# A change to a kernel

A Trainium2 kernel in Tile. Each change is traced through the code before it is run; then its result is given, and at the end why.

## The inputs

From the reference program:

~~~python
D_MODEL = 1024
BATCH = 1
SEQ = 256
DEPTH = 1
CHUNK = 64
MEM_LEN = 256
POOL_GROUPS = 4
POOL_WIDTH = 512
POOL_GROUP_DIM = POOL_WIDTH // POOL_GROUPS
POOL_WINDOWS = (2, 4, 8, 16)
CONV_WIDTH = 512
DW_WIDTH = 31
ATTN_HEADS = 4
ATTN_HEAD_DIM = 128
ATTN_WIDTH = ATTN_HEADS * ATTN_HEAD_DIM
N_BRANCH = 3
COL_POOL = POOL_WIDTH
COL_CONV = COL_POOL + 2 * CONV_WIDTH
COL_Q = COL_CONV + ATTN_WIDTH
IN_COLS = COL_Q + N_BRANCH * D_MODEL
N_EXPERTS = 32
TOP_K = 4
D_FF = D_MODEL
SWIGLU_LIMIT = 7.0
SWIGLU_ALPHA = 1.702
MOE_BLOCK = 256
LN_EPS = 1e-5
DEEPNORM_ALPHA = (2.0 * DEPTH) ** 0.25
DEEPNORM_BETA = (8.0 * DEPTH) ** -0.25
kernel_name = "hybrid_pool_conv_memattn_moe_deepnorm"
_first_inputs = setup_inputs
_narrow_inputs = setup_inputs
~~~

The reference program's inputs, by name, type and shape:

~~~text
x: float32 [1, 256, 1024]
mem: float32 [1, 256, 1024]
mem_ln_g: float32 [1024]
mem_ln_b: float32 [1024]
w_in: float32 [1, 1024, 5120]
b_in: float32 [1, 5120]
pool_w: float32 [1, 4, 128, 128]
pool_scale: float32 [1, 512]
pool_proj: float32 [1, 512, 1024]
conv_dw: float32 [1, 31, 512]
conv_dw_b: float32 [1, 512]
conv_ln_g: float32 [1, 512]
conv_ln_b: float32 [1, 512]
conv_pw: float32 [1, 512, 1024]
conv_pw_b: float32 [1, 1024]
w_kv: float32 [1, 1024, 1024]
attn_o: float32 [1, 512, 1024]
w_out: float32 [1, 1024, 1024]
b_out: float32 [1, 1024]
ln1_g: float32 [1, 1024]
ln1_b: float32 [1, 1024]
router_w: float32 [1, 1024, 32]
router_b: float32 [1, 32]
exp_up: float32 [1, 32, 1024, 2048]
exp_up_b: float32 [1, 32, 2048]
exp_down: float32 [1, 32, 1024, 1024]
exp_down_b: float32 [1, 32, 1024]
ln2_g: float32 [1, 1024]
ln2_b: float32 [1, 1024]
~~~

## The kernel

This version passes the check below. Parts that the changes do not touch are left out, as marked.

~~~python
from contextlib import ExitStack
import concourse.bass as bass
import concourse.tile as tile
from concourse import mybir
from concourse._compat import with_exitstack
F32 = mybir.dt.float32
F32R = mybir.dt.float32r
BF = mybir.dt.bfloat16
I32 = mybir.dt.int32
U32 = mybir.dt.uint32
AF = mybir.ActivationFunctionType
OP = mybir.AluOpType
AX = mybir.AxisListType
D = 1024
T = 256
NT = T // 128
KT = D // 128
NE = 32
TOPK = 4
FF = 1024
SLOT = 2048
RING = 19
TAPS = 31
NF = 34
NCONT = 8
AHEAD = 3
CAP = 64
EPS = 1e-5
ALPHA = 2.0 ** 0.25
LIMIT = 7.0
SWISH = 1.702
SCALE = 128 ** -0.5
V_BIN = 0
V_PSC = 40
V_DW = 44
V_DWB = V_DW + 4 * TAPS
V_CG = V_DWB + 4
V_CB = V_CG + 4
V_PWB = V_CB + 4
V_MG = V_PWB + 8
V_MB = V_MG + 8
V_L1G = V_MB + 8
V_L1B = V_L1G + 8
V_N = V_L1B + 8
@with_exitstack
def trunk(ctx: ExitStack, tc: tile.TileContext, A, out):
    nc = tc.nc
    ctx.enter_context(tc.manual_schedule())
    fix = ctx.enter_context(tc.tile_pool(name="fix", bufs=1))
    ring = ctx.enter_context(tc.tile_pool(name="ring", bufs=1))
    wk = ctx.enter_context(tc.tile_pool(name="wk", bufs=1))
    pspool = ctx.enter_context(tc.tile_pool(name="ps", bufs=1, space=bass.MemoryType.PSUM))
    banks = [0]
    def bank(shape=(128, 512)):
        banks[0] += 1
        return pspool.tile(list(shape), F32, name=f"bank{banks[0]}", tag=f"b{banks[0] % 8}")
    free = list(range(RING))
    counter = [0]
    def take(slot, dt=F32):
        counter[0] += 1
        if isinstance(slot, str):
            return wk.tile([128, SLOT], dt, name=f"r{counter[0]}", tag=slot)
        return ring.tile([128, SLOT], dt, name=f"r{counter[0]}", tag=f"r{slot}")
    def release(slot):
        if not isinstance(slot, str):
            free.append(slot)
    plan = []
    wf = A["w_front"]
    for i in range(NF):
        plan.append(("f", i))
    for e in range(NE):
        for k in range(KT):
            plan.append(("u", e, k))
        for k in range(4):
            plan.append(("d", e, k))
    loaded = {}
    pos = [0]
    def fetch(key, slot):
        t = take(slot)
        if key[0] == "f":
            nc.sync.dma_start(t, wf[key[1]])
        elif key[0] == "u":
            nc.sync.dma_start(t, A["exp_up"][key[1], key[2] * 128:(key[2] + 1) * 128, :])
        else:
            nc.sync.dma_start(
                t.rearrange("p (k n) -> p k n", k=2),
                A["exp_down"][key[1], key[2] * 256:(key[2] + 1) * 256, :].rearrange("(k p) n -> p k n", p=128))
        return t, slot
    early = {("u", 0, 0): "Y", ("u", 0, 1): "A"}
    def pump():
        while pos[0] < len(plan):
            key = plan[pos[0]]
            if key not in early and not free:
                return
            loaded[key] = fetch(key, early[key] if key in early else free.pop(0))
            pos[0] += 1
    def weight(key):
        if key not in loaded:
            pump()
        return loaded[key][0]
    def done(key):
        release(loaded.pop(key)[1])
        pump()
    held = [free.pop() for _ in range(NCONT + 2 * AHEAD)]
    cont = {}
    def hold(name, dt=F32):
        slot = held.pop(0)
        cont[name] = slot
        return take(slot, dt)
    def drop(*names):
        for n in names:
            held.append(cont.pop(n))
    def give(*names):
        for n in names:
            free.append(cont.pop(n))
        pump()
    parts_slots = [(held.pop(), held.pop()) for _ in range(AHEAD)]
    parts = {}
    def cut(hi, lo, src, eng=None):
        nc.scalar.copy(hi, src)
        (eng or nc.vector).tensor_sub(lo, src, hi.bitcast(F32))
    nextp = [1]
    def prep():
        i = nextp[0]
        nextp[0] += 1
        raw = weight(("f", i))
        hs, ls = parts_slots[i % AHEAD]
        h, l = take(hs, F32R), take(ls, F32R)
        cut(h, l, raw, nc.gpsimd if i % 4 == 3 else None)
        parts[i] = (h, l)
        done(("f", i))
    def part(i, k):
        while nextp[0] < min(i + AHEAD, NF):
            prep()
        h, l = parts.pop(i)
        return h.rearrange("p (k n) -> p k n", k=k), l.rearrange("p (k n) -> p k n", k=k)
    def mm3(ps, a, b, first, last):
        nc.tensor.matmul(ps, a[0], b[0], start=first, stop=False)
        nc.tensor.matmul(ps, a[0], b[1], start=False, stop=False)
        nc.tensor.matmul(ps, a[1], b[0], start=False, stop=last)
    xraw = hold("xT")
    xT = xraw.rearrange("p (k t) -> p k t", k=KT)
    w0 = hold("w0")
    HALF = SLOT // 2
# ... lines 145 to 151 left out
    vec = fix.tile([128, V_N], F32, name="vec")
    nc.scalar.dma_start(vec, A["vec"])
    mem = wk.tile([128, NT, D], F32, name="mem", tag="Y")
    nc.scalar.dma_start(mem, A["mem"].rearrange("(b p) d -> p b d", p=128))
    ident = fix.tile([128, 128], F32, name="ident")
    nc.scalar.dma_start(ident, A["ident"])
    tri = fix.tile([128, 128], BF, name="tri")
    ones = fix.tile([128, 128], BF, name="ones")
    sel = fix.tile([96, NE], BF, name="sel")
    onesm = fix.tile([128, 128], F32, name="onesm")
    iota_i = wk.tile([128, 4, CAP], I32, name="iota_i", tag="B")
    iota = fix.tile([128, 4, CAP], F32, name="iota")
    iota_e = fix.tile([128, NE], F32, name="iota_e")
    nc.vector.memset(onesm, 1.0 / 512)
    nc.gpsimd.iota(iota_i, pattern=[[CAP, 4], [1, CAP]], base=1, channel_multiplier=0)
    nc.gpsimd.tensor_copy(iota, iota_i)
    nc.gpsimd.memset(ones, 1.0)
    nc.gpsimd.tensor_scalar(iota_e, iota[:, 0, 0:NE], -1.0, None, op0=OP.add)
    def vcol(i):
        return vec[:, i:i + 1]
    def rsqrt_steps(y, v, t):
        nc.vector.tensor_scalar(t.bitcast(I32), v.bitcast(I32), 1, None, op0=OP.logical_shift_right)
        yield
        nc.vector.tensor_scalar(y.bitcast(I32), t.bitcast(I32), -1.0, float(0x5F3759DF), op0=OP.mult, op1=OP.add)
        yield
        for _ in range(3):
            nc.vector.tensor_mul(t, y, y)
            yield
            nc.vector.scalar_tensor_tensor(t, t, -0.5, v, op0=OP.mult, op1=OP.mult)
            yield
            nc.vector.scalar_tensor_tensor(y, t, 1.5, y, op0=OP.add, op1=OP.mult)
            yield
    def rsqrt(*a):
        for _ in rsqrt_steps(*a):
            pass
    def row_stats(srcs, name):
        st = wk.tile([128, NT, 2, 6], F32, name=name + "st")
        for b, src in enumerate(srcs):
            for n in range(2):
                nc.vector.bn_stats(st[:, b, n, :], src[:, n * 512:(n + 1) * 512])
        return finish_stats(st, name)
    def finish_stats(st, name):
        mv = wk.tile([128, NT, 2], F32, name=name + "mv")
        for b in range(NT):
            nc.vector.bn_aggr(mv[:, b, :], st[:, b])
        r = wk.tile([128, 3, NT], F32, name=name + "r")
        nc.vector.tensor_scalar(r[:, 0, :], mv[:, :, 1], EPS, None, op0=OP.add)
        rsqrt(r[:, 1, :], r[:, 0, :], r[:, 2, :])
        return [(mv[:, b, 0:1], r[:, 1, b:b + 1]) for b in range(NT)]
# ... lines 201 to 213 left out
    def pick(p, k, sl):
        return p[0][:, k, sl], p[1][:, k, sl]
    EV = slice(0, T)
    def cols_unit(i, act_parts, nk=KT, n=2):
        w = part(i, nk)
        out_ = []
        for j in range(0, n, 2):
            ps = bank((128, 2, T))
            for c in range(2):
                for k in range(nk):
                    mm3(ps[:, c, :], pick(w, k, slice((j + c) * 128, (j + c + 1) * 128)), pick(act_parts, k, EV),
                        k == 0, k == nk - 1)
            out_.append(ps)
        return out_
    def taps():
        for cs in ((0, 1), (2, 3)):
            for j in range(TAPS):
                for c in cs:
                    src = hpad[:, c, j:j + T]
                    w = vcol(V_DW + c * TAPS + j)
                    if j == 0:
                        nc.vector.tensor_scalar(acc[:, c, :], src, w, vcol(V_DWB + c), op0=OP.mult, op1=OP.add)
                    else:
                        nc.vector.scalar_tensor_tensor(acc[:, c, :], src, w, acc[:, c, :], op0=OP.mult, op1=OP.add)
                    yield
    conv_steps = taps()
    def conv(n):
        for _ in range(n):
            if next(conv_steps, "end") == "end":
                return
# ... lines 244 to 268 left out
    mraw = wk.tile([128, SLOT], F32, name="memT", tag="D")
# ... lines 270 to 272 left out
        ps = bank((128, 2, T))
# ... lines 274 to 282 left out
    x1 = fix.tile([128, NT, D], F32, name="x1")
    nc.gpsimd.dma_start(x1, A["x"].rearrange("(b p) d -> p b d", p=128))
    row = wk.tile([1, D], F32, name="row", tag="B")
    nc.gpsimd.dma_start(row, A["rows1"][:, 1])
    rw = fix.tile([128, KT, NE], F32, name="rw")
    nc.gpsimd.dma_start(rw, A["router_w"].rearrange("(k p) e -> p k e", p=128))
    rb = fix.tile([128, NE], F32, name="rb")
    nc.gpsimd.dma_start(rb, bass.AP(tensor=A["router_b"].tensor, offset=A["router_b"].offset, ap=[[0, 128], [1, NE]]))
    cons = fix.tile([128, 128 + NE], F32, name="cons")
    nc.gpsimd.dma_start(cons, A["cons"])
    bout = wk.tile([128, D], F32, name="bout", tag="A")
    nc.gpsimd.dma_start(bout, bass.AP(tensor=A["rows1"].tensor, offset=A["rows1"].offset, ap=[[0, 128], [1, D]]))
    ratio = fix.tile([128, 4, 16], F32, name="ratio")
    nc.gpsimd.dma_start(ratio, A["ratio"])
    u = hold("u")[:, :1088].rearrange("p (g t) -> p g t", g=4)
    sums = wk.tile([128, SLOT], F32, name="sums", tag="D")
# ... lines 299 to 302 left out
        ps, = cols_unit(4 + i, xs)
# ... lines 304 to 310 left out
    pw = wk.tile([128, 4, 128], F32, name="pw", tag="A")
# ... lines 312 to 316 left out
        ps, = cols_unit(6 + i, xs)
# ... lines 318 to 337 left out
    def y_parts(src, name):
        t = hold(name, F32R)
        cut(t[:, :1024], t[:, 1024:], src)
        return t[:, :1024].rearrange("p (k t) -> p k t", k=4), t[:, 1024:].rearrange("p (k t) -> p k t", k=4)
    for i in range(2):
        ps, = cols_unit(8 + i, ms)
# ... lines 344 to 346 left out
        ps = bank((128, 2, T))
# ... lines 348 to 359 left out
        ps = bank((128, 2, T))
# ... lines 361 to 367 left out
    ps = bank()
# ... lines 369 to 375 left out
    mxs = wk.tile([128, 4, 2, 2], F32, name="mxs")
    prob = hold("prob").rearrange("p (h b m) -> p h b m", h=4, b=2)
    for h in range(4):
        ps = bank((128, 2, T))
# ... lines 380 to 395 left out
    ebias = fix.tile([96, 3 * FF], BF, name="ebias")
    ebc = wk.tile([128, SLOT], F32, name="ebc", tag="D")
# ... lines 398 to 413 left out
    csn = fix.tile([128, NE], F32, name="csn")
    ps = bank()
    for k in range(KT):
        nc.tensor.matmul(ps[:, 0:NE], onesm, rw[:, k, :], start=k == 0, stop=k == KT - 1)
    nc.vector.tensor_scalar(csn, ps[:, 0:NE], 512.0, None, op0=OP.mult)
    def gates(base, idx, tile_, steps):
        for i in range(4):
            ps, = cols_unit(idx + i, xs)
            for c in range(2):
                m = 2 * i + c
                nc.scalar.activation(tile_[:, m, :], ps[:, c, :], AF.Sigmoid, bias=vcol(V_BIN + base + m))
            conv(steps)
    merged_raw = hold("merged")
    merged = merged_raw.rearrange("p (k t) -> p k t", k=KT)
    def project(idx, y, gate, first, bias, then=None):
        for j in range(2):
            for i, ps in enumerate(cols_unit(idx + j, y, 4, 4)):
# ... lines 431 to 436 left out
                else:
                    nc.vector.tensor_mul(gate[:, mm, :], ps, gate[:, mm, :])
                if not first:
                    nc.vector.tensor_add(merged[:, mm, :], merged[:, mm, :], gate[:, mm, :])
            if then:
# ... lines 442 to 447 left out
    next(bp)
    project(16, yps, merged, True, False)
    drop("yp")
    pTs = wk.tile([128, 2, 2, T], F32, name="pTs", tag="A")
    def prob_t(h):
        ps = bank((128, 2, T))
        for m in range(2):
            for b in range(NT):
                nc.tensor.transpose(ps[:, m, b * 128:(b + 1) * 128], prob[:, h, b, m * 128:(m + 1) * 128], ident)
        nc.scalar.copy(pTs[:, h % 2], ps)
    prob_t(0)
    for h in range(4):
        if h < 3:
            prob_t(h + 1)
        ps = bank((128, 2, T))
# ... lines 463 to 476 left out
    for c in range(4):
        nc.vector.tensor_sub(acc[:, c, :], acc[:, c, :], pm[:, 0, :])
        nc.scalar.activation(sq[:, c, :], acc[:, c, :], AF.Square)
    project(22, yas, ga, False, False)
    drop("ya", "g1")
    var = c1[:, 0:T]
# ... lines 483 to 485 left out
    def norm_steps():
        ps = bank((128, 2, T))
        for c in range(4):
            nc.tensor.matmul(ps[:, 0, :], onesm, sq[:, c, :], start=c == 0, stop=c == 3)
        nc.vector.tensor_scalar(var, ps[:, 0, :], EPS, None, op0=OP.add)
        yield
        yield from rsqrt_steps(rstd, var, scr)
# ... lines 493 to 496 left out
        for c in range(4):
            nc.scalar.activation(sq[:, c, :], acc[:, c, :], AF.Sigmoid, bias=vcol(V_CB + c), scale=vcol(V_CG + c))
            nc.vector.tensor_scalar(acc[:, c, :], acc[:, c, :], vcol(V_CG + c), vcol(V_CB + c), op0=OP.mult,
                                    op1=OP.add)
            yield
        for c in range(4):
# ... lines 503 to 509 left out
    row_b = wk.tile([1, D], F32, name="row_b", tag="B")
# ... lines 511 to 516 left out
    give("acc")
    gh_, gl_ = hold("gh", F32R), hold("gl", F32R)
    def merged_parts(j):
        for i in (2 * j, 2 * j + 1):
            sl = slice(i * 512, (i + 1) * 512)
            cut(gh_[:, sl], gl_[:, sl], merged_raw[:, sl])
    project(28, ycs, gc, False, True, merged_parts)
    drop("yc", "g2")
    give("merged")
    gs = (gh_.rearrange("p (k t) -> p k t", k=KT), gl_.rearrange("p (k t) -> p k t", k=KT))
    free.extend(held)
    held.clear()
    pump()
    lt = wk.tile([128, NT, 128], F32, name="lt", tag="B")
    x1T = wk.tile([128, KT, T], F32, name="x1T", tag="D")
    rt = fix.tile([128, 640], F32, name="rt")
    lg = rt[:, 0:64].rearrange("p (b e) -> p b e", b=2)
    slot = rt[:, 64:128].rearrange("p (b e) -> p b e", b=2)
    gate = rt[:, 128:192].rearrange("p (b e) -> p b e", b=2)
    maskf = rt[:, 192:256].rearrange("p (b e) -> p b e", b=2)
    hot = rt[:, 256:512].rearrange("p (b k e) -> p b k e", b=2, k=TOPK)
    top = rt[:, 512:528].rearrange("p (b k) -> p b k", b=2)
    idx = rt[:, 528:544].bitcast(U32).rearrange("p (b k) -> p b k", b=2)
    idf = rt[:, 544:552].rearrange("p (b k) -> p b k", b=2)
    w4 = rt[:, 552:560].rearrange("p (b k) -> p b k", b=2)
    sm = rt[:, 560:562]
    ng = rt[:, 562:564]
    maskb = fix.tile([128, 2, NE], BF, name="maskb")
    po = [[bank() for _ in range(2)] for _ in range(NT)]
    def w_out(w, i, b, n):
        for k in range(2):
            mm3(po[b][n], pick(gs, 2 * i + k, slice(b * 128, (b + 1) * 128)),
                pick(w, k, slice(n * 512, (n + 1) * 512)), i == 0 and k == 0, i == 3 and k == 1)
    def both(*gens):
        gens = list(gens)
        while gens:
            gens = [g for g in gens if next(g, "end") != "end"]
    st = wk.tile([128, NT, 2, 6], F32, name="l1st")
    mv = wk.tile([128, NT, 2], F32, name="l1mv")
    r1 = wk.tile([128, NT, 4], F32, name="l1r")
    def residual(b, n):
        half = x1[:, b, n * 512:(n + 1) * 512]
        nc.vector.tensor_add(half, po[b][n], half)
        nc.vector.bn_stats(st[:, b, n, :], half)
    def turn(b, i):
        ps = bank((128, 4, 128))
        for k in range(4):
            nc.tensor.transpose(ps[:, k, :], x1[:, b, (4 * i + k) * 128:(4 * i + k + 1) * 128], ident)
        nc.scalar.copy(x1T[:, 4 * i:4 * i + 4, b * 128:(b + 1) * 128], ps)
    def row_norm(b):
        nc.vector.bn_aggr(mv[:, b, :], st[:, b])
        yield
        nc.vector.tensor_scalar(r1[:, b, 0:1], mv[:, b, 1:2], EPS, None, op0=OP.add)
        yield
        yield from rsqrt_steps(r1[:, b, 1:2], r1[:, b, 0:1], r1[:, b, 2:3])
        nc.vector.scalar_tensor_tensor(r1[:, b, 3:4], mv[:, b, 0:1], -1.0, r1[:, b, 1:2], op0=OP.mult, op1=OP.mult)
        yield
        nc.vector.scalar_tensor_tensor(lg[:, b, :], csn, r1[:, b, 3:4], rb, op0=OP.mult, op1=OP.add)
    def normed(b):
        for n in range(2):
            half = x1[:, b, n * 512:(n + 1) * 512]
            nc.scalar.activation(half, half, AF.Identity, bias=r1[:, b, 3:4], scale=r1[:, b, 1:2])
    def logits(b):
        ps = bank()
        for k in range(KT):
            g = k % 4
            nc.tensor.matmul(ps[g * NE:(g + 1) * NE, 0:128], rw[:, k, :], x1T[:, k, b * 128:(b + 1) * 128],
                             start=k < 4, stop=k >= 4)
        nc.scalar.copy(lt[:, b, :], ps[:, 0:128])
        ps = bank()
        nc.tensor.matmul(ps[:, 0:NE], lt[:, b, :], cons[:, 128:], start=True, stop=True)
        return ps
    def chosen(b, ps):
        nc.vector.scalar_tensor_tensor(lg[:, b, :], ps[:, 0:NE], r1[:, b, 1:2], lg[:, b, :], op0=OP.mult, op1=OP.add)
        yield
        nc.vector.max(top[:, b, :], lg[:, b, :])
        yield
        nc.vector.max_index(idx[:, b, :], top[:, b, :], lg[:, b, :])
        yield
        nc.vector.tensor_tensor(hot[:, b], iota_e[:, None, :].to_broadcast([128, TOPK, NE]),
                                idx[:, b, 0:TOPK, None].to_broadcast([128, TOPK, NE]), op=OP.is_equal)
        yield
        with nc.allow_low_precision(reason="at most one of the four terms is 1, the others are 0"):
            nc.vector.tensor_reduce(maskb[:, b, :], hot[:, b].rearrange("p k e -> p e k"), axis=AX.X, op=OP.add)
    for i in range(2):
        w = part(30 + i, 2)
# ... lines 603 to 606 left out
    for b in range(NT):
        for n in range(2):
# ... lines 609 to 613 left out
            if (b, n) == (1, 0):
                for i in range(2):
                    turn(0, i)
    give("gh", "gl")
    for hs, ls in parts_slots:
        free.extend((hs, ls))
    pump()
    turn(1, 0)
# ... lines 622 to 624 left out
    both(row_norm(1), chosen(0, ps0))
    for b in range(NT):
        normed(b)
    ps = bank()
    nc.tensor.matmul(ps[:, 0:32], tri, maskb[:, 0, :], start=True, stop=True)
    both(chosen(1, ps1))
    nc.tensor.matmul(ps[:, 32:64], ones, maskb[:, 0, :], start=True, stop=False)
    nc.tensor.matmul(ps[:, 32:64], tri, maskb[:, 1, :], start=False, stop=True)
    nc.tensor.matmul(ps[:, 64:96], ones, maskb[:, 0, :], start=True, stop=False)
    nc.tensor.matmul(ps[:, 64:96], ones, maskb[:, 1, :], start=False, stop=True)
    nc.vector.scalar_tensor_tensor(slot, ps[:, 0:64].rearrange("p (b e) -> p b e", b=2), 1.0, maskb, op0=OP.add,
                                   op1=OP.mult)
    cnt = fix.tile([1, NE], I32, name="cnt")
    ps_r = ps
    def late_router():
        nc.vector.tensor_scalar(ng, top[:, :, 0], -1.0, None, op0=OP.mult)
        for b in range(NT):
            nc.scalar.activation(w4[:, b, :], top[:, b, 0:TOPK], AF.Exp, bias=ng[:, b:b + 1],
                                 accum_out=sm[:, b:b + 1])
        nc.vector.reciprocal(sm, sm)
        for b in range(NT):
            nc.vector.tensor_scalar(w4[:, b, :], w4[:, b, :], sm[:, b:b + 1], None, op0=OP.mult)
            nc.vector.tensor_tensor(hot[:, b], hot[:, b], w4[:, b, :, None].to_broadcast([128, TOPK, NE]), op=OP.mult)
            nc.vector.tensor_reduce(gate[:, b, :], hot[:, b].rearrange("p k e -> p e k"), axis=AX.X, op=OP.add)
    def residual_rows():
        acc_y = wk.tile([128, NT, D], F32, name="acc_y", tag="Y")
        for b in range(NT):
            nc.gpsimd.tensor_mul(acc_y[:, b, :], x1[:, b, :], gb1[:, 0, :])
            nc.gpsimd.tensor_add(acc_y[:, b, :], acc_y[:, b, :], gb1[:, 1, :])
            nc.gpsimd.tensor_scalar(acc_y[:, b, :], acc_y[:, b, :], ALPHA, 0.0, op0=OP.mult, op1=OP.add)
        return acc_y
    gd = wk.tile([128, SLOT], F32, name="gd", tag="A")
    gl = gd[:, :1024].rearrange("p (i n) -> p i n", i=2)
    dsb = gd[:, 1024:]
    xg = wk.tile([128, KT, 2, CAP], F32, name="xg", tag="B")
    wd_ = wk.tile([128, SLOT], F32, name="wd_", tag="D")
    sg = wd_[:, 0:512]
    act = wd_[:, 512:1024]
    actT = wd_[:, 1024:1536].rearrange("p (c j) -> p c j", c=4)
    gt = wd_[:, 1536:1792]
    actTo = fix.tile([128, 4, 128], F32, name="actTo")
    oh = fix.tile([128, 2, 2, CAP], F32, name="oh")
    gh = fix.tile([128, 2, 2, CAP], F32, name="gh")
    accs = []
    def hots(e):
        io = iota[:, 0, None, :].to_broadcast([128, 2, CAP])
        for b in range(NT):
            nc.vector.tensor_tensor(oh[:, b], io, slot[:, b, e:e + 2, None].to_broadcast([128, 2, CAP]),
                                    op=OP.is_equal)
    def gated(e):
        io = iota[:, 0, None, :].to_broadcast([128, 2, CAP])
        for b in range(NT):
            for s in range(2):
                nc.vector.tensor_scalar(gh[:, b, s], iota[:, 0], slot[:, b, e + s:e + s + 1],
                                        gate[:, b, e + s:e + s + 1], op0=OP.is_equal, op1=OP.mult)
    def rows_of(dst, ps, k):
        nc.scalar.activation(dst, ps, AF.Identity, bias=vcol(V_L1B + k), scale=vcol(V_L1G + k))
    def gather():
        for i in range(2):
            ps = bank((128, 4, 2 * CAP))
            for c in range(4):
                k = 4 * i + c
                for b in range(NT):
                    nc.tensor.matmul(ps[:, c, :], x1[:, b, k * 128:(k + 1) * 128], oh[:, b], start=b == 0,
                                     stop=b == 1)
            for c in range(4):
                rows_of(xg[:, 4 * i + c].rearrange("p s j -> p (s j)"), ps[:, c, :], 4 * i + c)
    def gate_t(dst):
        ps = bank()
        for b in range(NT):
            nc.tensor.transpose(ps[:, b * 128:(b + 1) * 128], gh[:, b], ident)
        nc.scalar.copy(dst, ps[:, 0:T])
    def up(e, rows, last=True):
        psg, psl = bank(), bank()
        bias = sel[:, e:e + 1].to_broadcast([96, CAP])
        outs = [(p[h * 64:h * 64 + 64], (2 * i + h) * 512) for i, p in enumerate((psg, psl)) for h in range(2)]
        for o, n in outs:
            nc.tensor.matmul(o, bias, ebias[:, n:n + 512], start=True, stop=False)
        for k in range(KT):
            w = weight(("u", e, k))
            for o, n in outs:
                nc.tensor.matmul(o, rows(k), w[:, n:n + 512], start=False, stop=k == KT - 1)
            if last:
                done(("u", e, k))
        return psg, psl
    def swiglu(psg, psl):
        nc.vector.tensor_scalar(gl[:, 0], psg, LIMIT, None, op0=OP.min)
        nc.scalar.activation(sg, gl[:, 0], AF.Sigmoid, scale=SWISH)
        nc.vector.tensor_scalar(gl[:, 1], psl, LIMIT, -LIMIT, op0=OP.min, op1=OP.max)
        nc.vector.scalar_tensor_tensor(gl[:, 1], gl[:, 1], 1.0, gl[:, 0], op0=OP.add, op1=OP.mult)
        nc.vector.tensor_mul(act, gl[:, 1], sg)
    def act_t(actT):
        ps = bank((128, 4, 128))
        for c in range(4):
            nc.tensor.transpose(ps[:, c, :], act[:, c * 128:(c + 1) * 128], ident)
        nc.scalar.copy(actT, ps)
    def down(e, actT, last=True):
        psd = bank()
        bias = sel[:, e:e + 1].to_broadcast([96, CAP])
        for h in range(2):
            nc.tensor.matmul(psd[h * 64:h * 64 + 64], bias, ebias[:, 2048 + h * 512:2560 + h * 512], start=True,
                             stop=False)
        for k in range(KT):
            w = weight(("d", e, k // 2)).rearrange("p (k n) -> p k n", k=2)
            for h in range(2):
                nc.tensor.matmul(psd[h * 64:h * 64 + 64], actT[:, k % 4, (k // 4) * 64:(k // 4) * 64 + 64],
                                 w[:, k % 2, h * 512:(h + 1) * 512], start=False, stop=k == KT - 1)
            if last and k % 2:
                done(("d", e, k // 2))
        return psd
    def add(ps, b, h):
        y = accs[0][:, b, h * 512:(h + 1) * 512]
        nc.vector.tensor_add(y, ps, y)
    def scatter():
        for b in range(NT):
            for h in range(2):
                ps = bank()
                nc.tensor.matmul(ps, gt[:, b * 128:(b + 1) * 128], dsb[:, h * 512:(h + 1) * 512], start=True,
                                 stop=True)
                add(ps, b, h)
    xo = sg.rearrange("p (k j) -> p k j", k=KT)
    def more_rows(e, blk, n):
        io = iota[:, blk, None, :].to_broadcast([128, 2, CAP])
        for b in range(NT):
            nc.vector.tensor_scalar(oh[:, b], io, slot[:, b, e:e + 1], None, op0=OP.is_equal)
        for i in range(2):
            ps = bank((128, 4, 2 * CAP))
            for c in range(4):
                k = 4 * i + c
                for b in range(NT):
                    nc.tensor.matmul(ps[:, c, :], x1[:, b, k * 128:(k + 1) * 128], oh[:, b], start=b == 0,
                                     stop=b == 1)
            for c in range(4):
                rows_of(xo[:, 4 * i + c, 0:n], ps[:, c, 0:n], 4 * i + c)
    def more_up(e, blk):
        more_rows(e, blk, CAP)
        ps2 = up(e, lambda k: xo[:, k, :], False)
        swiglu(*ps2)
        act_t(actTo)
    def more_down(e, blk):
        for b in range(NT):
            nc.vector.tensor_scalar(gh[:, b], iota[:, blk, None, :].to_broadcast([128, 2, CAP]), slot[:, b, e:e + 1],
                                    gate[:, b, e:e + 1], op0=OP.is_equal, op1=OP.mult)
        go = gl[:, 1, 0:T]
        gate_t(go)
        psd = down(e, actTo, False)
        nc.scalar.copy(gl[:, 0], psd)
        for b in range(NT):
            for h in range(2):
                ps = bank()
                nc.tensor.matmul(ps, go[h * 64:h * 64 + 64, b * 128:(b + 1) * 128], gl[h * 64:h * 64 + 64, 0],
                                 start=True, stop=True)
                add(ps, b, h)
    def few_up(e):
        more_rows(e, 1, 32)
        psu = bank()
        bias = sel[:, e:e + 1].to_broadcast([96, 32])
        for j in range(4):
            nc.tensor.matmul(psu[j * 32:j * 32 + 32], bias, ebias[:, j * 512:(j + 1) * 512], start=True, stop=False,
                             tile_position=(0, j * 32))
        for k in range(KT):
            w = weight(("u", e, k))
            for j in range(4):
                nc.tensor.matmul(psu[j * 32:j * 32 + 32], xo[:, k, 0:32], w[:, j * 512:(j + 1) * 512], start=False,
                                 stop=k == KT - 1, tile_position=(0, j * 32))
        g, l = gl[0:64, 0], gl[0:64, 1]
        nc.vector.tensor_scalar(g, psu[0:64], LIMIT, None, op0=OP.min)
        nc.scalar.activation(sg[0:64], g, AF.Sigmoid, scale=SWISH)
        nc.vector.tensor_scalar(l, psu[64:128], LIMIT, -LIMIT, op0=OP.min, op1=OP.max)
        nc.vector.scalar_tensor_tensor(l, l, 1.0, g, op0=OP.add, op1=OP.mult)
        nc.vector.tensor_mul(act[0:64], l, sg[0:64])
        ps = bank((128, 4, 64))
        for c in range(4):
            nc.tensor.transpose(ps[:, c, :], act[0:64, c * 128:(c + 1) * 128], ident[0:64, 0:64])
        nc.scalar.copy(actTo[:, :, 0:64], ps)
    def few_down(e):
        gx = act.rearrange("p (n b q) -> p n b q", n=2, b=2)
        nc.vector.memset(act, 0.0)
        io = iota[:, 1, None, 0:32].to_broadcast([128, 2, 32])
        for h in range(2):
            for b in range(NT):
                nc.vector.tensor_scalar(gx[:, h, b].rearrange("p (i n j) -> p i n j", i=2, n=2)[:, :, h, :], io,
                                        slot[:, b, e:e + 1], gate[:, b, e:e + 1], op0=OP.is_equal, op1=OP.mult)
        ps = bank((128, 2, T))
        for h in range(2):
            for b in range(NT):
                nc.tensor.transpose(ps[:, h, b * 128:(b + 1) * 128], gx[:, h, b], ident)
        go = gl[:, 1].rearrange("p (h t) -> p h t", h=2)
        nc.scalar.copy(go, ps)
        psd = bank()
        bias = sel[:, e:e + 1].to_broadcast([96, 32])
        for h in range(2):
            nc.tensor.matmul(psd[h * 32:h * 32 + 32], bias, ebias[:, 2048 + h * 512:2560 + h * 512], start=True,
                             stop=False, tile_position=(0, h * 32))
        for c in range(4):
            for i in range(2):
                k = 4 * i + c
                w = weight(("d", e, k // 2)).rearrange("p (k n) -> p k n", k=2)
                for h in range(2):
                    q = (2 * i + h) * 32
                    nc.tensor.matmul(psd[q:q + 32], actTo[:, c, i * 32:i * 32 + 32],
                                     w[:, k % 2, h * 512:(h + 1) * 512], start=i == 1 and c == 0, stop=c == 3,
                                     tile_position=(0, q))
        nc.scalar.copy(gl[:, 0], psd)
        for b in range(NT):
            for h in range(2):
                ps = bank()
                nc.tensor.matmul(ps, go[:, h, b * 128:(b + 1) * 128], gl[:, 0], start=True, stop=True)
                add(ps, b, h)
    def more(e, blk):
        more_up(e, blk)
        more_down(e, blk)
    def far(n, e):
        with tc.If(n > 2 * CAP):
            more(e, 2)
            with tc.If(n > 3 * CAP):
                more(e, 3)
    def count(e):
        return nc.values_load(cnt[0:1, e:e + 1], min_val=0, max_val=T)
    def load_ring(key):
        loaded[key] = fetch(key, free.pop(0))
    def overflow(e):
        n = count(e)
        with tc.If(n > CAP, preferred_fallthrough_block=False):
            if e == 0:
                for k in range(KT):
                    load_ring(("u", e, k))
                for k in range(4):
                    load_ring(("d", e, k))
            with tc.If(n > CAP + 32) as many:
                more(e, 1)
                far(n, e)
            with many.Else():
                few_up(e)
                few_down(e)
            if e == 0:
                for k in range(KT):
                    free.append(loaded.pop(("u", e, k))[1])
                for k in range(4):
                    free.append(loaded.pop(("d", e, k))[1])
    hots(0)
    gather()
    for e in range(NE):
        par = e % 2
        n = None
        if e == NE - 1:
            r2 = take(free.pop(0))[0:1].rearrange("p (r d) -> p r d", r=2)
            nc.scalar.dma_start(r2, A["rows2"])
            gb = take(free.pop(0)).rearrange("p (r d) -> p r d", r=2)
            for r in range(2):
                nc.gpsimd.partition_broadcast(gb[:, r, :], r2[:, r, :], channels=128)
        if e > 0:
            n = count(e)
            with tc.If(n > CAP, preferred_fallthrough_block=False):
                with tc.If(n > CAP + 32) as many:
                    far(n, e)
                    more_up(e, 1)
                with many.Else():
                    few_up(e)
            if par and e < NE - 1:
                hots(e + 1)
            elif not par:
                gated(e)
        if e == 0:
            late_router()
            gated(e)
        ps2 = up(e, lambda k: xg[:, k, par, :])
        if e == 0:
            nc.vector.tensor_copy(cnt, ps_r[0:1, 64:96])
        swiglu(*ps2)
        if e == 0:
            acc_y = residual_rows()
            accs.append(acc_y)
            give("gb1")
            act_t(actT)
            gate_t(gt)
        else:
            if par == 0:
                scatter()
                gate_t(gt)
            elif e < NE - 1:
                gather()
            act_t(actT)
        if n is not None:
            with tc.If(n > CAP, preferred_fallthrough_block=False):
                with tc.If(n > CAP + 32) as many:
                    more_down(e, 1)
                with many.Else():
                    few_down(e)
        if e == NE - 1:
            overflow(0)
            z = [[bank() for h in range(2)] for b in range(NT)]
            for b in range(NT):
                for h in range(2):
                    nc.tensor.matmul(z[b][h], ident, acc_y[:, b, h * 512:(h + 1) * 512], start=True, stop=False)
        psd = down(e, actT)
        for h in range(2):
            nc.scalar.copy(dsb[par * 64:par * 64 + 64, h * 512:(h + 1) * 512], psd[h * 64:h * 64 + 64])
    st = wk.tile([128, NT, 2, 6], F32, name="l2st")
    for b in range(NT):
        for h in range(2):
            nc.tensor.matmul(z[b][h], gt[:, b * 128:(b + 1) * 128], dsb[:, h * 512:(h + 1) * 512], start=False,
                             stop=True)
            nc.vector.bn_stats(st[:, b, h, :], z[b][h])
    for b, (m, r) in enumerate(finish_stats(st, "l2")):
        for h in range(2):
            sl = slice(h * 512, (h + 1) * 512)
            y = acc_y[:, b, sl]
            nc.vector.scalar_tensor_tensor(y, z[b][h], m, gb[:, 0, sl], op0=OP.subtract, op1=OP.mult)
            nc.vector.scalar_tensor_tensor(y, y, r, gb[:, 1, sl], op0=OP.mult, op1=OP.add)
            nc.sync.dma_start(out[b * 128:(b + 1) * 128, sl], y)
def kernel(**inputs):
    import numpy as np
    import concourse.bacc as bacc
    from concourse.bass_utils import run_bass_kernel_spmd
    I = {k: np.asarray(v) for k, v in inputs.items()}
    w_in, w_kv = I["w_in"][0], I["w_kv"][0]
    def cols(w, *starts):
        w = np.concatenate([w[:, s:s + 128] for s in starts], axis=1)
        return w.reshape(KT, 128, 256).transpose(1, 0, 2).reshape(128, SLOT)
    def krows(w):
        return [w[i * 256:(i + 1) * 256].reshape(2, 128, D).transpose(1, 0, 2).reshape(128, SLOT)
                for i in range(w.shape[0] // 256)]
    def halves(w):
        return [w[:, i * 512:(i + 1) * 512].reshape(4, 128, 512).transpose(1, 0, 2).reshape(128, SLOT)
                for i in range(2)]
    def run_of(w, base, n):
        return [cols(w, base + 256 * i, base + 256 * i + 128) for i in range(n)]
    wf = [cols(w_in, 512 + 128 * c, 1024 + 128 * c) for c in range(4)]
    wf += run_of(w_in, 0, 2) + run_of(w_in, 1536, 2) + run_of(w_kv, 0, 4)
# ... lines 955 to 958 left out
    def per_part(v):
        return v.reshape(-1, 128).T
    dw = I["conv_dw"][0].reshape(TAPS, 4, 128).transpose(2, 1, 0).reshape(128, 4 * TAPS)
    vec = np.concatenate([per_part(I["b_in"][0]), per_part(I["pool_scale"][0]), dw, per_part(I["conv_dw_b"][0]),
                          per_part(I["conv_ln_g"][0]), per_part(I["conv_ln_b"][0]), per_part(I["conv_pw_b"][0]),
                          per_part(I["mem_ln_g"]), per_part(I["mem_ln_b"]),
                          per_part(I["ln1_g"][0]), per_part(I["ln1_b"][0])], axis=1)
    eb = np.concatenate([I["exp_up_b"][0], I["exp_down_b"][0]], axis=1)
    eye = np.eye(128, dtype=np.float32)
    cons = np.zeros((128, 128 + NE), np.float32)
# ... lines 969 to 977 left out
    ins = {
# ... lines 979 to 983 left out
        "ebias": eb.reshape(NE, 6, 512).transpose(1, 0, 2).reshape(6 * NE, 512),
        "exp_up": I["exp_up"][0], "exp_down": I["exp_down"][0], "ident": eye, "cons": cons, "ratio": ratio,
    }
    nc = bacc.Bacc("TRN2", target_bir_lowering=False, num_devices=1)
    arrays, aps = {}, {}
    for name, a in ins.items():
        a = np.ascontiguousarray(a)
        arrays[f"in_{name}_dram"] = a
        aps[name] = nc.dram_tensor(f"in_{name}_dram", a.shape, mybir.dt.from_np(a.dtype), kind="ExternalInput").ap()
    out = nc.dram_tensor("out_0_dram", (T, D), F32, kind="ExternalOutput").ap()
    with tile.TileContext(nc) as tc:
        trunk(tc, aps, out)
    r = run_bass_kernel_spmd(nc, [arrays], core_ids=[0])
    return r.results[0]["out_0_dram"].reshape(1, T, D)
~~~

## The check

Each version is built for the chip and then run in the instruction-level simulator with its race detector on. The run must end, and the outputs must be finite and agree with the reference within bounds. A version can fail by a data race, a semaphore race, a deadlock, NaN or inf, wrong values, a read of memory that it has not written, or a refusal by the build. The simulator fills memory that was never written with NaN and refuses most reads of bytes that still belong to an earlier tile. Tile gives a tile its slot at its first write; tiles of one tag take their slots in the order in which the code first writes them, while other ready work may be reordered; a deadlock over slots is found when the kernel is built.

## Change 1, to the kernel above

~~~diff
--- before.py
+++ after.py
@@ -25,6 +25,7 @@
 NCONT = 8
 AHEAD = 3
 CAP = 64
+LATE = 4
 EPS = 1e-5
 ALPHA = 2.0 ** 0.25
 LIMIT = 7.0
@@ -50,10 +51,11 @@
     ring = ctx.enter_context(tc.tile_pool(name="ring", bufs=1))
     wk = ctx.enter_context(tc.tile_pool(name="wk", bufs=1))
     pspool = ctx.enter_context(tc.tile_pool(name="ps", bufs=1, space=bass.MemoryType.PSUM))
-    banks = [0]
+    banks = [0, 0]
     def bank(shape=(128, 512)):
         banks[0] += 1
-        return pspool.tile(list(shape), F32, name=f"bank{banks[0]}", tag=f"b{banks[0] % 8}")
+        banks[1] += 1
+        return pspool.tile(list(shape), F32, name=f"bank{banks[1]}", tag=f"b{banks[0] % 8}")
     free = list(range(RING))
     counter = [0]
     def take(slot, dt=F32):
@@ -68,11 +70,13 @@
     wf = A["w_front"]
     for i in range(NF):
         plan.append(("f", i))
-    for e in range(NE):
-        for k in range(KT):
-            plan.append(("u", e, k))
-        for k in range(4):
-            plan.append(("d", e, k))
+    for e in range(NE + 1):
+        if e < NE:
+            for k in range(KT):
+                plan.append(("u", e, k))
+        if e > 0:
+            for k in range(4):
+                plan.append(("d", e - 1, k))
     loaded = {}
     pos = [0]
     def fetch(key, slot):
@@ -529,18 +533,18 @@
     pump()
     lt = wk.tile([128, NT, 128], F32, name="lt", tag="B")
     x1T = wk.tile([128, KT, T], F32, name="x1T", tag="D")
-    rt = fix.tile([128, 640], F32, name="rt")
+    rt = fix.tile([128, 528], F32, name="rt")
     lg = rt[:, 0:64].rearrange("p (b e) -> p b e", b=2)
     slot = rt[:, 64:128].rearrange("p (b e) -> p b e", b=2)
     gate = rt[:, 128:192].rearrange("p (b e) -> p b e", b=2)
-    maskf = rt[:, 192:256].rearrange("p (b e) -> p b e", b=2)
-    hot = rt[:, 256:512].rearrange("p (b k e) -> p b k e", b=2, k=TOPK)
-    top = rt[:, 512:528].rearrange("p (b k) -> p b k", b=2)
-    idx = rt[:, 528:544].bitcast(U32).rearrange("p (b k) -> p b k", b=2)
-    idf = rt[:, 544:552].rearrange("p (b k) -> p b k", b=2)
-    w4 = rt[:, 552:560].rearrange("p (b k) -> p b k", b=2)
-    sm = rt[:, 560:562]
-    ng = rt[:, 562:564]
+    hot = rt[:, 192:448].rearrange("p (b k e) -> p b k e", b=2, k=TOPK)
+    top = rt[:, 448:464].rearrange("p (b k) -> p b k", b=2)
+    idx = rt[:, 464:480].bitcast(U32).rearrange("p (b k) -> p b k", b=2)
+    w4 = rt[:, 480:488].rearrange("p (b k) -> p b k", b=2)
+    sm = rt[:, 488:490]
+    ng = rt[:, 490:492]
+    over = rt[0:1, 492:492 + NE]
+    most = rt[0:1, 524:525]
     maskb = fix.tile([128, 2, NE], BF, name="maskb")
     po = [[bank() for _ in range(2)] for _ in range(NT)]
     def w_out(w, i, b, n):
@@ -634,7 +638,7 @@
     nc.tensor.matmul(ps[:, 64:96], ones, maskb[:, 1, :], start=False, stop=True)
     nc.vector.scalar_tensor_tensor(slot, ps[:, 0:64].rearrange("p (b e) -> p b e", b=2), 1.0, maskb, op0=OP.add,
                                    op1=OP.mult)
-    cnt = fix.tile([1, NE], I32, name="cnt")
+    cnt = fix.tile([1, NE + 1], I32, name="cnt")
     ps_r = ps
     def late_router():
         nc.vector.tensor_scalar(ng, top[:, :, 0], -1.0, None, op0=OP.mult)
@@ -662,9 +666,9 @@
     act = wd_[:, 512:1024]
     actT = wd_[:, 1024:1536].rearrange("p (c j) -> p c j", c=4)
     gt = wd_[:, 1536:1792]
-    actTo = fix.tile([128, 4, 128], F32, name="actTo")
+    gh = wd_[:, 1792:].rearrange("p (b s j) -> p b s j", b=2, s=2)
+    actTos = [fix.tile([128, 4, 128], F32, name=f"actTo{i}") for i in range(2)]
     oh = fix.tile([128, 2, 2, CAP], F32, name="oh")
-    gh = fix.tile([128, 2, 2, CAP], F32, name="gh")
     accs = []
     def hots(e):
         io = iota[:, 0, None, :].to_broadcast([128, 2, CAP])
@@ -760,14 +764,14 @@
         more_rows(e, blk, CAP)
         ps2 = up(e, lambda k: xo[:, k, :], False)
         swiglu(*ps2)
-        act_t(actTo)
+        act_t(actTos[e % 2])
     def more_down(e, blk):
         for b in range(NT):
             nc.vector.tensor_scalar(gh[:, b], iota[:, blk, None, :].to_broadcast([128, 2, CAP]), slot[:, b, e:e + 1],
                                     gate[:, b, e:e + 1], op0=OP.is_equal, op1=OP.mult)
         go = gl[:, 1, 0:T]
         gate_t(go)
-        psd = down(e, actTo, False)
+        psd = down(e, actTos[e % 2], False)
         nc.scalar.copy(gl[:, 0], psd)
         for b in range(NT):
             for h in range(2):
@@ -796,7 +800,7 @@
         ps = bank((128, 4, 64))
         for c in range(4):
             nc.tensor.transpose(ps[:, c, :], act[0:64, c * 128:(c + 1) * 128], ident[0:64, 0:64])
-        nc.scalar.copy(actTo[:, :, 0:64], ps)
+        nc.scalar.copy(actTos[e % 2][:, :, 0:64], ps)
     def few_down(e):
         gx = act.rearrange("p (n b q) -> p n b q", n=2, b=2)
         nc.vector.memset(act, 0.0)
@@ -822,7 +826,7 @@
                 w = weight(("d", e, k // 2)).rearrange("p (k n) -> p k n", k=2)
                 for h in range(2):
                     q = (2 * i + h) * 32
-                    nc.tensor.matmul(psd[q:q + 32], actTo[:, c, i * 32:i * 32 + 32],
+                    nc.tensor.matmul(psd[q:q + 32], actTos[e % 2][:, c, i * 32:i * 32 + 32],
                                      w[:, k % 2, h * 512:(h + 1) * 512], start=i == 1 and c == 0, stop=c == 3,
                                      tile_position=(0, q))
         nc.scalar.copy(gl[:, 0], psd)
@@ -831,42 +835,58 @@
                 ps = bank()
                 nc.tensor.matmul(ps, go[:, h, b * 128:(b + 1) * 128], gl[:, 0], start=True, stop=True)
                 add(ps, b, h)
-    def more(e, blk):
-        more_up(e, blk)
-        more_down(e, blk)
-    def far(n, e):
-        with tc.If(n > 2 * CAP):
-            more(e, 2)
-            with tc.If(n > 3 * CAP):
-                more(e, 3)
     def count(e):
         return nc.values_load(cnt[0:1, e:e + 1], min_val=0, max_val=T)
-    def load_ring(key):
-        loaded[key] = fetch(key, free.pop(0))
-    def overflow(e):
+    def arms(n, many, few):
+        with tc.If(n > CAP, preferred_fallthrough_block=False):
+            at = banks[0]
+            with tc.If(n > CAP + 32) as test:
+                many()
+            banks[0] = at
+            with test.Else():
+                few()
+        banks[0] = at
+    def extra_up(e):
+        arms(ns[e], lambda: more_up(e, 1), lambda: few_up(e))
+    def extra_down(e):
+        if e > 0:
+            arms(ns[e], lambda: more_down(e, 1), lambda: few_down(e))
+    def base(e):
+        return 2 * CAP if e else CAP
+    def rest(e):
         n = count(e)
-        with tc.If(n > CAP, preferred_fallthrough_block=False):
-            if e == 0:
-                for k in range(KT):
-                    load_ring(("u", e, k))
-                for k in range(4):
-                    load_ring(("d", e, k))
-            with tc.If(n > CAP + 32) as many:
-                more(e, 1)
-                far(n, e)
-            with many.Else():
-                few_up(e)
-                few_down(e)
-            if e == 0:
-                for k in range(KT):
-                    free.append(loaded.pop(("u", e, k))[1])
-                for k in range(4):
-                    free.append(loaded.pop(("d", e, k))[1])
+        with tc.If(n > base(e)):
+            keys = [("u", e, k) for k in range(KT)] + [("d", e, k) for k in range(4)]
+            kept = {key: loaded[key] for key in keys if key in loaded}
+            for key in keys:
+                if key not in kept:
+                    loaded[key] = fetch(key, free.pop(0))
+            def blocks(blk):
+                more_up(e, blk)
+                more_down(e, blk)
+                if blk < 3:
+                    with tc.If(n > (blk + 1) * CAP):
+                        blocks(blk + 1)
+            blocks(base(e) // CAP)
+            for key in keys:
+                if key not in kept:
+                    free.append(loaded.pop(key)[1])
+    def second(e):
+        psd = down(e, actT)
+        p = e % 2 * 64
+        for h in range(2):
+            nc.scalar.copy(dsb[p:p + 64, h * 512:(h + 1) * 512], psd[h * 64:h * 64 + 64])
     hots(0)
     gather()
+    nc.vector.tensor_copy(cnt[:, 0:NE], ps_r[0:1, 64:96])
+    nc.vector.tensor_scalar(over, ps_r[0:1, 64:96], -2.0 * CAP, 0.0, op0=OP.add, op1=OP.max)
+    nc.vector.tensor_scalar(over[:, 0:1], ps_r[0:1, 64:65], -1.0 * CAP, 0.0, op0=OP.add, op1=OP.max)
+    nc.vector.tensor_reduce(most, over, axis=AX.X, op=OP.max)
+    nc.vector.tensor_copy(cnt[:, NE:NE + 1], most)
+    late_router()
+    ns = {}
     for e in range(NE):
         par = e % 2
-        n = None
         if e == NE - 1:
             r2 = take(free.pop(0))[0:1].rearrange("p (r d) -> p r d", r=2)
             nc.scalar.dma_start(r2, A["rows2"])
@@ -874,52 +894,42 @@
             for r in range(2):
                 nc.gpsimd.partition_broadcast(gb[:, r, :], r2[:, r, :], channels=128)
         if e > 0:
-            n = count(e)
-            with tc.If(n > CAP, preferred_fallthrough_block=False):
-                with tc.If(n > CAP + 32) as many:
-                    far(n, e)
-                    more_up(e, 1)
-                with many.Else():
-                    few_up(e)
-            if par and e < NE - 1:
-                hots(e + 1)
-            elif not par:
-                gated(e)
-        if e == 0:
-            late_router()
-            gated(e)
-        ps2 = up(e, lambda k: xg[:, k, par, :])
-        if e == 0:
-            nc.vector.tensor_copy(cnt, ps_r[0:1, 64:96])
+            ns[e] = count(e)
+        if 0 < e < LATE:
+            extra_up(e)
+        if par and e < NE - 1:
+            hots(e + 1)
+        ps2 = up(e, lambda k: xg[:, k, par, :], e < LATE)
+        if par and e < NE - 1:
+            gather()
+        extra_down(e - 1)
         swiglu(*ps2)
         if e == 0:
             acc_y = residual_rows()
             accs.append(acc_y)
             give("gb1")
-            act_t(actT)
+        if par == 0:
+            gated(e)
+        if e > 0:
+            second(e - 1)
+        act_t(actT)
+        if e >= LATE:
+            extra_up(e)
+            for k in range(KT):
+                done(("u", e, k))
+        if par == 0:
+            if e > 0:
+                scatter()
             gate_t(gt)
-        else:
-            if par == 0:
-                scatter()
-                gate_t(gt)
-            elif e < NE - 1:
-                gather()
-            act_t(actT)
-        if n is not None:
-            with tc.If(n > CAP, preferred_fallthrough_block=False):
-                with tc.If(n > CAP + 32) as many:
-                    more_down(e, 1)
-                with many.Else():
-                    few_down(e)
-        if e == NE - 1:
-            overflow(0)
-            z = [[bank() for h in range(2)] for b in range(NT)]
-            for b in range(NT):
-                for h in range(2):
-                    nc.tensor.matmul(z[b][h], ident, acc_y[:, b, h * 512:(h + 1) * 512], start=True, stop=False)
-        psd = down(e, actT)
+    extra_down(NE - 1)
+    with tc.If(nc.values_load(cnt[0:1, NE:NE + 1], min_val=0, max_val=T) > 0, preferred_fallthrough_block=False):
+        for e in range(NE):
+            rest(e)
+    z = [[bank() for h in range(2)] for b in range(NT)]
+    for b in range(NT):
         for h in range(2):
-            nc.scalar.copy(dsb[par * 64:par * 64 + 64, h * 512:(h + 1) * 512], psd[h * 64:h * 64 + 64])
+            nc.tensor.matmul(z[b][h], ident, acc_y[:, b, h * 512:(h + 1) * 512], start=True, stop=False)
+    second(NE - 1)
     st = wk.tile([128, NT, 2, 6], F32, name="l2st")
     for b in range(NT):
         for h in range(2):
~~~

### Trace

1. Hunks in order.
- `LATE = 4` is added.
- `banks` becomes two counters: `banks[0]` picks the PSUM tag, `banks[1]` only names the tile.
- `plan` now orders u(e) before d(e-1), with d(31) last.
- `rt` shrinks from 640 to 528 columns. `hot`, `top`, `idx`, `w4`, `sm`, `ng` move, and `over` and `most` are new.
- `cnt` gains a column.
- `gh` moves into `wd_` (tag D), and `actTo` becomes two tiles chosen by `e % 2`.
- `far`, `more`, `overflow` and `load_ring` go. `arms`, `extra_up`, `extra_down`, `rest` and `second` come.
- Before the loop: the counts, the maximum, and `late_router()`.
- In the loop: gather and `extra_down(e - 1)` stand between `up(e)` and `swiglu`. The main down runs one expert later, and the extra up comes late for e >= 4.
- Tail: `extra_down(31)`, a guarded `rest`, then `z` and `second(31)`.

2. `rt` layout. `hot` is 192:448 (2*4*32 = 256), `top` 448:464, `idx` 464:480, `w4` 480:488, `sm` 488:490, `ng` 490:492, `over` 492:524, `most` 524:525. Nothing overlaps and 525 <= 528. The removed `maskf` and `idf` have no printed user. Closed for the printed lines.

3. Counts. `ps_r` columns 64:96 are written by the two `ones` matmuls before `hots(0)`. Only `gather` (two banks) lies between that bank and its reads, so its tag has not come round. `over` is one PSUM input with immediates, which VectorE may take. `most` reads `over` after it is written. `cnt[:, NE:NE + 1]` is written by `tensor_copy(..., most)` before its load in the tail. Closed.

4. Is `gh` in `wd_` safe? Columns 1792:2048 are 256 floats = 2*2*64, beside `gt` at 1536:1792. `x1T`, the earlier tag D tile, was last used in `logits`. `gated(e)` writes `gh` at even e, after `extra_down(e - 1)` has used it for the extra block, and `gate_t(gt)` reads it in the same trip. No clobber.

5. Space. `fix` grows by 2048 (second `actTo`), loses 1024 (`gh`) and 448 (`rt`), and gains at most 32 for `cnt`: about 608 bytes. Ring 19*8192 = 155648. Tags Y, A, D 24576 and B 4096. The printed `fix` tiles padded to 32 bytes: 896 + 512 + 256 + 256 + 64 + 512 + 1024 + 128 + 8192 + 1024 + 128 + 640 + 256 + 6144 + 128 + 2112 + 128 + 160 + 4096 + 1024 = 27680. The sum is 212000 against about 208 KiB. Small `wk` tiles on printed lines add about 400 to 550. Small tiles on left-out lines could use the rest, so this is tight and stays open.

6. Ring slots. At e = 4, u(4) holds 8 slots until after `extra_up(4)`, and d(3) holds 4 until `second(3)`. That is 12 of 19, and plan order puts u(4) then d(3) ahead of u(5). For e = 31, `r2` and `gb` take two more: 14. In the tail d(31) holds 4, leaving 13 free, and `rest(e)` needs 12, or 8 for e = 31. The ring closes.

7. SBUF scratch. `extra_up(3)` writes `actTos[1]` before `extra_down(2)` reads `actTos[0]`, so the pair separates them. For e >= 4, `extra_up(e)` overwrites `sg`, `act` and `gl` only after `act_t(actT)` has read `act`. `oh`: at e = 3 `extra_up(3)` uses it, then `hots(4)` writes it, then gather reads it. At e = 5 gather comes before `extra_up(5)`. Closed.

8. PSUM tags. Who holds a bank across the new block? `ps2 = up(e, ...)` returns `psg` and `psl`, and their readers are in `swiglu(*ps2)`, now after `gather()` and `extra_down(e - 1)`. Let `psg` be bank number n.
- Even trip, e = 2: `psg` n, `psl` n+1, no gather. `extra_down(1)`, many arm: `gate_t` n+2, `psd` n+3, four output banks n+4..n+7. Eight distinct tags, so it fits exactly. The few arm takes `ps`, `psd` and four outputs, also six; `banks[0] = at` starts it at the same point. Fits.
- e = 1: gather takes n+2 and n+3, and `extra_down(0)` returns without work because of `if e > 0`. Fits.
- e = 3: `psg` n, `psl` n+1. `if par and e < NE - 1: gather()` takes n+2 and n+3. Then `extra_down(2)` runs: `gate_t` n+4, `psd` n+5, outputs n+6, n+7, n+8, n+9. Since `tag=f"b{banks[0] % 8}"`, n+8 is the tag of `psg` and n+9 that of `psl`.

9. Does a reset help? `at = banks[0]` is taken after gather's two banks, and the resets happen only between arms and after them. Within one arm all six numbers advance. Either arm therefore reaches n+8 on its third output, (b, h) = (1, 0), and n+9 on the fourth.

10. Can `psg` be freed earlier? The pool has `bufs=1`, so the new tile's first matmul needs `psg` released, and that needs the read `tensor_scalar(gl[:, 0], psg, LIMIT, ...)` in `swiglu(3)`. That read stands after the If containing the matmul. Could reordering lift it ahead? It writes `gl[:, 0]`, which `more_down` writes by `nc.scalar.copy(gl[:, 0], psd)` and reads as the matmul's moving operand, so it must follow the If's use of `gl`. The few arm has the same `copy(gl[:, 0], psd)` and matmul on `gl[:, 0]`. The cycle is: output matmul (1, 0) waits for the release of `psg`, the release waits for `swiglu(3)`, and `swiglu(3)` waits for the If block. Both arms are built whatever the counts are, so the input data do not matter.

11. Remaining places. At odd e from 5 to 29 the same ten banks recur. At e = 31 gather is skipped and eight fit. The late `extra_up(e)` holds no outer PSUM result. In the tail `z` holds four banks and `second(31)` takes one. No further fault shows there.

12. Forecast. The slot cycle at e = 3 is certain on every schedule and is met while slots are assigned at build, before any value is computed. The open space total of step 5 is the only rival, a refusal by the build, and it is merely possible. The expected first failure is a deadlock over the PSUM tag of `psg`.

Verdict before the run: it deadlocks (chance of passing: 4 in 100).

### Result

The version deadlocked.

~~~text
DeadlockException: Deadlock detected!
Tile bank141_3586 (needed by I-3552, BassTileConditionalBlock from kernel.py::841) is waiting for a slot of tag 'b6' of pool 'ps' (bufs=1); all of that tag's slots are held by bank133_3472.
If the tiles on a line above must be live at the same time, raise bufs= for their tag or give some of them another tag.
  line 1004, in kernel: with tile.TileContext(nc) as tc:
~~~

## Trying a fix

Steps 8 to 10 found it. bank141, the third output bank of the many arm in `extra_down(2)`, lies eight names after bank133, which is `psg`, and wants its tag b6. The block I-3552 from line 841 therefore waits for `swiglu(3)`, which stands behind it. `gather()` takes two banks first, so the arm's last two outputs come round to the tags of `psg` and `psl`.

~~~diff
--- before.py
+++ after.py
@@ -901,7 +901,7 @@
             hots(e + 1)
         ps2 = up(e, lambda k: xg[:, k, par, :], e < LATE)
+        extra_down(e - 1)
         if par and e < NE - 1:
             gather()
-        extra_down(e - 1)
         swiglu(*ps2)
         if e == 0:
~~~

Each arm of `extra_down` now takes n+2 to n+7, beside `psg` and `psl`; the reset then lets `gather()` take n+2 and n+3. The same holds from e = 5 to 29. Neither down arm touches `oh` or `xg`, and the late `extra_up(e)` still follows `gather()`, so moving it loses no data. Printed tiles total about 212544 of about 212,800 bytes, and the patch leaves every SBUF tile as it was; a later fault at run time remains the risk. Chance of passing: 79 in 100.

The patched version passed the check.

The pass confirms that the slot cycle is gone and that no other fault stops the check; the patched version was not run on a chip. The patch cures the fault and gives up only having `gather()` ahead of the extra down block. "bank133, which is `psg`" and "in `extra_down(2)`" are likely readings: the message names neither the trip nor which of the held pair it met. No other printed place needs mending.

## Why change 1 failed

The deciding rule comes from the code's tags and the message: `bank()` rotates eight tags with `bufs=1`, and a conditional block is scheduled as one unit, so when banks are held across it, they and those taken after them up to its end in either arm must fit in eight. Before the change at most the copy into `cnt` at e = 0 stood between `up` and `swiglu(*ps2)`, so no bank was taken while the pair was held.

On a chip. The build stops while the instructions are being ordered, so no program exists and nothing reaches a chip.

The trace in hindsight. Steps 8 to 10 decided it, by the real cause: ten banks on eight tags at the odd trips from 3 to 29, with `at` read after the two banks of `gather()`, so the resets do not help. The message confirms the tag wait. The 8-name gap fits both the trace's n+8 against `psg` and its n+9 against `psl`; it does not show which trip was met. The patched version leaves every SBUF tile as it was and passes, so it settles the open space doubt of step 5, which rested partly on left-out lines, and it supports the closings on ring slots and scratch in steps 6 and 7.

To carry over. When a change moves allocations from a rotating set of one-slot PSUM tags between a producer and its readers, follow the rotation through that interval on each loop parity and in each conditional arm, with the held banks and any reset of the counter included. The fault comes where the rotation returns to a held tag and the reader that would free it must wait for the new bank's writer or for the conditional block around that writer. A plain count of banks is not the test: the patched odd trips still take ten, but the reset gives `gather()` two tags that the finished block has freed.
